# A change to a kernel

A Trainium2 kernel in raw Bass. Each change is traced through the code before it is run; then its result is given, and at the end why.

## The inputs

From the reference program:

~~~python
D_MODEL = 1024
BATCH = 1
SEQ = 256
DEPTH = 1
D_MIX = D_MODEL
ATTN_HEAD_DIM = 64
ATTN_HEADS = (D_MIX // 2) // ATTN_HEAD_DIM
ATTN_WIDTH = ATTN_HEADS * ATTN_HEAD_DIM
DILATED_PATTERNS = ((128, 1), (512, 4), (2048, 16))
ALIBI_MAX_BIAS = 8.0
HGRN_KEY_DIM = 128
HGRN_VAL_DIM = 128
HGRN_HEADS = (D_MIX - ATTN_WIDTH) // HGRN_VAL_DIM
HGRN_WIDTH = HGRN_HEADS * HGRN_VAL_DIM
HGRN_FDIM = HGRN_HEADS * HGRN_KEY_DIM
HGRN_CHUNK = 64
IN_SPLITS = (ATTN_WIDTH, ATTN_WIDTH, ATTN_WIDTH, HGRN_FDIM, HGRN_FDIM, HGRN_FDIM, HGRN_WIDTH, HGRN_WIDTH)
D_IN = 3 * ATTN_WIDTH + 3 * HGRN_FDIM + 2 * HGRN_WIDTH
N_EXPERTS = 16
CAPACITY_FACTOR = 2
D_FF_EXPERT = D_MODEL
NORM_EPS = 1e-6
NEG_INF = -1e30
HEAD_DIM = 64
D_RWKV = D_MODEL // 2
RWKV_HEADS = D_RWKV // HEAD_DIM
DECAY_LORA = 64
ICL_LORA = 64
GATE_LORA = 128
RWKV_GN_EPS = 64e-5
D_MOBA = D_MODEL // 2
MOBA_HEADS = D_MOBA // HEAD_DIM
MOBA_BLOCK = 256
MOBA_TOPK = 3
MOBA_Q_CHUNK = 32
D_SSM = D_MODEL // 2
def setup_inputs(seed=0):
    out = dict(first_inputs(seed))
    for name, value in second_inputs(seed + 1).items():
        if name != "x":
            out[name + "_2"] = value
    return out
def setup_inputs(seed=0):
    import zlib
    import numpy as np
    out = dict(_drawn_inputs(seed))
    spreads = {}
    factors = {'attn_q_norm_w': 5.498,
     'attn_k_norm_w': 5.786,
     'hgrn_lb_fwd': 4.572,
     'hgrn_lb_bwd': 6.532,
     'hgrn_out_norm_w': 3.288,
     'norm2_w': 2.838,
     'rwkv_w2_2': 5.016,
     'rwkv_a0_2': 8.0,
     'rwkv_k_k_2': 37.032,
     'rwkv_k_a_2': 5.346,
     'rwkv_ln_w_2': 34.56,
     'rwkv_ln_b_2': 64.0,
     'ssm_a_re_2': 200.0,
     'ssm_glu_b_2': 58.331,
     'gate_b_2': 4.498,
     'router_group_b_2': 19.154,
     'router_expert_b_2': 17.732,
     'ln2_b_2': 2.735,
     'ssm_a_im_2': 53.736,
     'ssm_b_re_2': 57.872,
     'ssm_b_im_2': 64.0,
     'ssm_c_re_2': 64.0,
     'ssm_c_im_2': 64.0,
     'ssm_log_dt_2': 46.176}
    for name, (base, spread) in spreads.items():
        noise = np.random.default_rng([zlib.crc32(name.encode()), seed]).standard_normal(out[name].shape)
        drawn = base * np.exp(spread * noise) if base else spread * noise
        out[name] = jnp.asarray(drawn.astype(out[name].dtype))
    for name, factor in factors.items():
        out[name] = (out[name] * factor).astype(out[name].dtype)
    return out
~~~

## The kernel

This version passes the check below. Parts that the changes do not touch are left out, as marked.

~~~python
from contextlib import ExitStack
import numpy as np
import concourse.bass as bass
from concourse import mybir
F32 = mybir.dt.float32
ALU = mybir.AluOpType
ACT = mybir.ActivationFunctionType
AXX = mybir.AxisListType.X
P = 128
SEQ = 256
NT = SEQ // P
DM = 1024
KD = DM // P
# ... lines 14 to 16 left out
E1, CAP, FF1 = 16, 32, 1024
# ... lines 18 to 23 left out
SLOTS, UNIT = 6, 4096
# ... lines 25 to 32 left out
    parts, at = [], {}
# ... lines 34 to 72 left out
LATE_VECTORS = [("ln1_w", 8), ("ln1_b", 8), ("ln1_w_by_eight", 8), ("ln1_b_by_eight", 8)]
ROW_VECTORS = [("out_norm_w", 128), ("router_b", 36), ("mu", 1536), ("w0", HW), ("a0", HW), ("k_k", HW),
# ... lines 75 to 91 stand in the diff
    "rw_scaled": ("hg_ms", 1), "rw_T": ("hg_rows", 1), "rw_products_out": ("hg_out", 2),
    "rw_inv": ("o1_out0", 4), "rw_xv_out": ("n2_ms", 1), "rw_state": ("n2_rows", 2), "rw_x": ("n2_T", 3),
    "rw_y": ("r_max", 2), "rw_gn_ms": ("r_aff", 1), "rw_y_rows": ("r_slots", 1), "rw_out": ("r_chosen", 2),
    "mb_rows": ("r_gated", 1), "pt_out0": ("r_xin", 10), "pu_out1": ("n1_squares", 2),
    "pr_out0": ("n1_sd", 1), "pm_out0": ("da_sd", 1),
    "glu_sigmoid": ("da_exp", 8), "rw_lora_act": ("da_probsT", 8),
# ... lines 98 to 104 stand in the diff
    "l1_mean": ("b2_T", 2), "l1_var": ("pu_out0", 1), "l1_out": ("ssm_bT", 1), "x2_T": ("ssm_rotated", 8),
    "r2_gmax": ("ssm_scanned", 8), "r2_emax": ("ssm_y", 4), "r2_chosen": ("ssm_gelu_inner", 1),
# ... lines 107 to 115 left out
class Stage:
    def __init__(self, tensor=None, vector=None, scalar=None, gpsimd=None, sync=None, done=None, held=(),
                 mag=None, v=None, y=None, parts=None):
        self.parts = parts
        self.tensor, self.vector, self.scalar, self.gpsimd, self.sync = tensor, vector, scalar, gpsimd, sync
        self.done, self.held, self.mag, self.v, self.y = done, held, mag, v, y
# ... lines 122 to 127 left out
    return Stage(tensor=whole(tensor), vector=whole(vector), scalar=whole(scalar),
                 parts=(tensor, vector, scalar), **other)
def take_turns(eng, order, **named):
    programs = {letter: program(eng) for letter, program in named.items()}
    for which in order + "".join(letter * 99 for letter in named):
        next(programs[which], None)
# ... lines 134 to 169 left out
def two_blocks(nc, D, const_at, stop=99):
# ... lines 171 to 173 left out
    def inc(name):
        while name in shared:
            name = shared[name][0]
        if name not in sems:
            sems[name] = ctx.enter_context(nc.semaphore(name))
        return sems[name]
    def count(name, n):
        base, first = 0, name
        while name in shared:
            base += shared[name][1]
            name = shared[name][0]
        return inc(first), n + base
    with ctx:
        TOTAL = 52800
        arena = ctx.enter_context(nc.sbuf_tensor("arena", [P, TOTAL], F32))
        psum = ctx.enter_context(nc.psum_tensor("psum", [P, 8, 512], F32))
        ring = [arena[:, s * UNIT:(s + 1) * UNIT] for s in range(SLOTS)]
# ... lines 191 to 217 left out
            return bass.AP(tensor=D["rows"].tensor, offset=a, ap=[[0, P], [1, b - a]])
# ... lines 219 to 227 left out
        ident = const("ident")
        places2 = ctx.enter_context(nc.sbuf_tensor("places2", [1, TRIPLES + 2], mybir.dt.int32))
        x_sb = cols.take("x", NT * DM).rearrange("p (t d) -> p t d", t=NT)
        def bank(b, n=512):
            return psum[:, b, 0:n]
# ... lines 233 to 251 left out
        U_E1 = len(first_units)
        U_B2 = U_E1 + UNITS_E1
# ... lines 254 to 263 left out
        U_SSM, U_RWKV, U_LORA, U_GLU, U_GATE, U_UP, U_OUT2 = (U_B2 + x for x in (0, 1, 4, 7, 9, 15, 18))
        U_MOBA = [U_B2 + x for x in (5, 6, 8)]
        U_END = U_B2 + len(b2)
        def slot_number(u):
            if u < U_E1:
                return u % A_SLOTS
            if u < U_B2:
                return e1_order[u - U_E1]
            return b2_order[(u - U_B2) % B2_SLOTS]
        def slot_loads(s):
# ... lines 274 to 280 stand in the diff
            return ring[slot_number(u)][:, 0:k * n].rearrange("p (k n) -> p k n", k=k)
        def unit_ready(eng, u):
            loads = sum(slot_number(v) == slot_number(u) for v in range(u + 1))
            eng.wait_ge(*count(f"slot_loaded{slot_number(u)}", 16 * loads))
        def load_unit(sp, u, unit):
            src, k, n = unit
            before = [v for v in range(u) if slot_number(v) == slot_number(u)]
# ... lines 288 to 293 stand in the diff
            sp.dma_start(vec_sb, D["vectors"][:, 0:n_vec]).then_inc(inc("first_loaded"), 16)
            load_unit(sp, 0, first_units[0])
            sp.dma_start(const_sb[:, STAYS:], D["consts"][:, STAYS:n_const]).then_inc(inc("const_loaded"), 16)
            sp.dma_start(rows_a, row_source("out_norm_w", "router_b")).then_inc(inc("const_loaded"), 16)
            sp.dma_start(w_router.rearrange("p (k e) -> p k e", k=KD), D["w_router"].rearrange("k p e -> p k e"))\
              .then_inc(inc("router_loaded"), 16)
            for u, unit in enumerate(first_units[1:], 1):
                load_unit(sp, u, unit)
        def norm_turned(tag, src, out, weight, scratch, ones, diagonal, spread):
            ss, sd, rs = tiny(2), tiny(2), tiny(2)
            def scalar(act):
# ... lines 305 to 307 left out
                act.wait_ge(*count("x_loaded", 16))
# ... lines 309 to 314 left out
            def tensor(pe):
                pe.wait_ge(*count("first_loaded", 32))
                pe.wait_ge(*count("x_loaded", 16))
                for j in range(KD // 2):
                    for k in (2 * j, 2 * j + 1):
                        for t in range(NT):
                            mm = pe.transpose(bank(j)[:, (k % 2) * SEQ + t * P:(k % 2) * SEQ + (t + 1) * P],
                                              src[:, t, k * P:(k + 1) * P], ident)
                    mm.then_inc(inc(tag + "_turned"), 1)
                pe.wait_ge(*count(tag + "_rows", NT))
                pe.matmul(bank(7, SEQ), ones, diagonal, start=True, stop=True).then_inc(inc(tag + "_spread"), 1)
            def vector(dve):
# ... lines 327 to 339 left out
                for j in range(KD // 2):
                    dve.wait_ge(*count(tag + "_turned", j + 1))
                    for k in (2 * j, 2 * j + 1):
                        last = dve.scalar_tensor_tensor(out[:, k], bank(j)[:, (k % 2) * SEQ:(k % 2 + 1) * SEQ], weight[:, k:k + 1],
# ... lines 344 to 359 left out
        def project(tag, lhs, ready, jobs, lanes=2, v_copy=None, a_copy=None, after=(), places=(0, 1, 2, 3), by_k=None):
# ... lines 361 to 363 left out
            def tensor(pe):
                pe.wait_ge(*count(*ready))
                for sem, n in after:
                    pe.wait_ge(*count(sem, n))
                finished = 0
                for j, (u, kind, sub, n, kt, out) in enumerate(jobs):
                    w = slot(u, kt, n)
                    unit_ready(pe, u)
                    if j >= n_places:
                        pe.wait_ge(*count(f"{tag}_out{(j - n_places) % lanes}", (j - n_places) // lanes + 1))
                    b = bank(places[j % n_places])
                    blocks = [(b[:, 0:n], None)] if kind == "tok" else \
                        [(b[:, e * SEQ:(e + 1) * SEQ], (2 * sub + e) * P) for e in range(2)]
                    for o, c in blocks:
# ... lines 378 to 383 stand in the diff
                            else:
                                mm = pe.matmul(o, w[:, k, c:c + P], lhs[:, k, :],
                                               start=(k == 0), stop=(k == kt - 1))
                            if finished:
                                mm.then_inc(inc("units_used"), 1)
                                finished = 0
                            if kind == "tok" and k == kt // 2 - 1 or kind == "T" and k == kt - 1 and c // P % 2 == 0:
                                yield
                    mm.then_inc(inc(tag + "_product"), 1)
                    finished = j + 1 == len(jobs) or jobs[j + 1][0] != u
                    if j + 1 < len(jobs):
                        yield
                pe.wait_ge(*count(tag + "_product", len(jobs)))
                pe.sem_inc(inc("units_used"), 1)
# ... lines 398 to 405 left out
            return in_parts(tensor, lambda dve: copies(dve, 0, v_copy), lambda act: copies(act, 1, a_copy),
                         done=[(f"{tag}_out{n}", (len(jobs) + lanes - 1 - n) // lanes) for n in range(lanes)])
# ... lines 408 to 417 left out
        def attention_by_pairs(tag, src, inputs_done, out, mask, norm, qkT=None, banks_free=(), out_banks=(7, 7), second_free=(),
# ... lines 419 to 441 left out
            def prepare(dve):
# ... lines 443 to 449 left out
                for t in range(NT):
                    v = qk[:, t].rearrange("p (h d) -> p h d", d=HD)
                    last = dve.tensor_tensor(v, v, along(sd[:, 16 * t:16 * t + 16], HD, 2), ALU.mult)
# ... lines 453 to 531 left out
            def softmax(dve):
                step = vchain(dve)
                def bias(h):
# ... lines 535 to 546 left out
                    for t, c in both:
                        last = dve.scalar_tensor_tensor(s[:, t, c], dist[:, t, c], -2.0 ** -(h + 1),
# ... lines 549 to 654 left out
        def hgrn():
# ... lines 656 to 705 left out
                pe.sem_inc(inc("units_used"), 1)
# ... lines 707 to 754 left out
            def gates(dve):
                step = vchain(dve)
                for j in range(6):
                    dve.wait_ge(*count("hg_sigmoids", j + 1))
                    two = slice(512 * (j % 2), 512 * (j % 2) + 512)
                    if j < 2:
                        dve.wait_ge(*count("hg_projected", j + 1))
                        last = dve.tensor_tensor(qs[:, two], raw(j), sig[:, two], ALU.mult)
# ... lines 763 to 778 left out
            def levels(dve):
                step = vchain(dve)
                dve.wait_ge(*count("const_loaded", 32))
                for l in range(7):
                    n = 1 << l
                    for half, number in halves(l):
                        dve.wait_ge(*count("hg_level", number))
                        part = slice(half * (512 >> l), (half + 1) * (512 >> l))
# ... lines 787 to 791 left out
                        for arr, lower, upper in ((q2, t_b[:, :, 1], t_f[:, :, 0]), (k2, t_f[:, :, 1], t_b[:, :, 0])):
                            for u, other in ((0, lower), (1, upper)):
                                v = arr[:, u, 512 * half:512 * half + 512].rearrange("p (j u i) -> p j u i", u=2, i=n)[:, :, u]
                                last = dve.tensor_tensor(v, v, along(other, n, 2), ALU.mult)
# ... lines 796 to 805 left out
            def spots(dve):
# ... lines 807 to 811 left out
                for r, s, c in at:
                    last = dve.tensor_tensor(score[r, :, s, c:c + 32], score[r, :, s, c:c + 32], along(eye[r], GH, 1), ALU.mult)
                step(last)
                for r, s, c in at:
                    last = dve.tensor_tensor(score[r, :, s, c:c + 32], score[r, :, s, c:c + 32], nearv[r, :, s], ALU.add)
                last.then_inc(inc("hg_score"), 1)
            def rows(dve):
# ... lines 819 to 873 left out
            def products(pe):
# ... lines 875 to 884 left out
                for sem, n in proj2.done:
                    pe.wait_ge(*count(sem, n))
# ... lines 887 to 907 left out
        gated, crossed = h2[:, 0], h2[:, 1]
# ... lines 909 to 914 stand in the diff
            pe.matmul(b[:, 0:n], ident, along(ident, n // P, 1), start=True, stop=True)
        def out_and_route():
            aff = tiny(NT * E1).rearrange("p (t e) -> p t e", t=NT)
# ... lines 918 to 930 left out
            def project_first(pe):
# ... lines 932 to 953 left out
            def tensor(pe):
# ... lines 955 to 977 left out
                pe.sem_inc(inc("units_used"), 2)
# ... lines 979 to 1002 left out
                for half in range(2):
                    for j in range(4):
                        gather(pe, 4 * half + j, bank(2 + half)[:, j * P:(j + 1) * P], slice(0, first))
                    pe.wait_ge(*count("r_gathered", half + 1))
            def gather(pe, k, o, slots):
                for t in range(NT):
                    mm = pe.matmul(o, h2[:, t, k * P:(k + 1) * P], by_tile[:, t, slots], start=(t == 0), stop=(t == NT - 1))
                if slots.start or k % 4 == 3:
                    mm.then_inc(inc("r_gathered"), 1)
            def gather_other(pe, k):
# ... lines 1013 to 1017 left out
            def take_other(dve, k):
                dve.wait_ge(*count("r_gathered", 2 + k + 1))
                dve.tensor_scalar(xin[:, FIRST:E1, k], bank(6 + k % 2)[:, 0:others].rearrange("p (e c) -> p e c", c=CAP),
                                  vec["norm2_w_by_four"][:, k:k + 1], None, ALU.mult).then_inc(inc("r_xin"), 1)
            def turn_gated(pe, n):
                src = (gated, crossed)[n // 2].rearrange("p (t c) -> p t c", t=NT)
                pe.wait_ge(*count(("r_gated", "r_gated_crossed")[n // 2], 1))
                if n == 3:
                    pe.wait_ge(*count("r_gated_T", 1))
                for g in range(2):
                    for t in range(NT):
# ... lines 1029 to 1034 stand in the diff
                               bank((5, 6, 7, 5)[n]).rearrange("p (g s) -> p g s", g=2), ACT.Copy).then_inc(inc("r_gated_T"), 1)
            def scalar(act):
                def square(n, t, c):
                    act.activation(h2[:, t, c], x_sb[:, t, c], ACT.Square, scale=DM ** -0.5, accum_out=squares[:, n:n + 1])\
                       .then_inc(inc("n2_squares"), 1)
                    act.wait_ge(*count("n2_squares", n + 1))
                def rows(t):
# ... lines 1042 to 1062 left out
            def weights_first(dve):
                dve.wait_ge(*count("router_loaded", 16))
                dve.tensor_tensor(wr, wr, along(vec["norm2_w"], E1, 2), ALU.mult).then_inc(inc("r_weighted"), 1)
            def vector(dve):
                step = vchain(dve)
                def add_out(t, c):
                    dve.wait_ge(*count("o1_product", 2 * t + c + 1))
                    part = x_sb[:, t, 512 * c:512 * (c + 1)]
# ... lines 1071 to 1119 left out
                for half in range(2):
                    dve.wait_ge(*count("r_gathered", half + 1))
# ... lines 1122 to 1125 left out
            def gate(dve):
                dve.wait_ge(*count("r_gathered", 2 + KD))
                dve.tensor_tensor(gated.rearrange("p (a c) -> p a c", c=CAP), chosen.rearrange("p (a c) -> p a c", c=CAP),
                                  along(aff.rearrange("p t e -> p (t e)"), CAP, 2), ALU.mult).then_inc(inc("r_gated"), 1)
            def gpsimd(pool):
# ... lines 1131 to 1133 left out
                pool.wait_ge(*count("r_gathered", 2 + KD))
                for h in range(2):
                    for e in range(2):
                        c = slice(CAP * e, CAP * e + CAP)
# ... lines 1138 to 1151 stand in the diff
            def sync(sp):
                for e in range(E1):
                    for j, (name, half) in enumerate(weights):
# ... lines 1155 to 1162 left out
                        if before:
                            sp.wait_ge(*count("units_used", before[-1] + 1))
                        src = D[name][e, 512 * half:512 * half + 512, :].rearrange("(p k) n -> p k n", p=P)
                        if u < U_B2 - 1:
                            sp.dma_start(slot(u, 4, DM), src).then_inc(inc(f"slot_loaded{slot_number(u)}"), 16)
                        else:
                            sp.dma_start(slot(u, 4, DM)[:, 0:2], src[:, 0:2]).then_inc(inc(f"slot_loaded{slot_number(u)}"), 16)
                            sp.dma_start(slot(u, 4, DM)[:, 2:4], src[:, 2:4]).then_inc(inc("last_loaded"), 16)
            def tensor(pe):
                def combine(g):
                    pe.wait_ge(*count("r_gated_T", 4))
                    for j in range(4):
                        n, t = j // 2, j % 2
                        if t == 0:
# ... lines 1177 to 1185 stand in the diff
                        for half in range(2):
                            if e == 0 and which == 0:
# ... lines 1188 to 1190 left out
                            for j in range(4):
                                k = 4 * half + j
                                for c, n in enumerate(QUARTERS):
                                    mm = pe.matmul(ps[32 * c:32 * c + 32], xin[:, e, k], w[:, j, 256 * n:256 * n + 256],
                                                   start=(k == 0), stop=(k == KD - 1))
                                    if k == 0 and c == 0 and (which or e % 4):
                                        mm.then_inc(inc("units_used"), 1)
# ... lines 1198 to 1203 stand in the diff
                        pe.wait_ge(*count("r_xin", 2 + KD))
                        for n in range(3):
                            turn_gated(pe, n)
                    pe.wait_ge(*count("e1_hid", e + 1))
                    by_four = hid.rearrange("p (q j) -> p j q", j=4)
                    for c in range(4):
                        for r in (slice(0, 64), slice(64, 128)):
                            mm = pe.matmul(turned_ps[r, 64 * c:64 * c + 64], by_four[r, c], ident[r, r], start=True, stop=True)
                            if c == 0 and r.start == 0:
# ... lines 1213 to 1224 stand in the diff
                                               w[:, j, 512 * n:512 * n + 512],
                                               start=(half == 0 and j == 0), stop=(half == 1 and j == 3))
# ... lines 1227 to 1235 stand in the diff
                    act.wait_ge(*count("e1_gate", e + 1))
                    act.activation(hid, gate_ps, ACT.Sigmoid).then_inc(inc("e1_sigmoid"), 1)
                    if e == 3:
                        for n in range(3):
                            copy_gated(act, n)
                    act.wait_ge(*count("e1_turned", e + 1))
# ... lines 1242 to 1250 stand in the diff
                for e in range(E1):
                    dve.wait_ge(*count("e1_sigmoid", e + 1))
# ... lines 1253 to 1255 left out
                    dve.tensor_tensor(hid, hid, up_ps, ALU.mult).then_inc(inc("e1_hid"), 1)
                    for k in beside.get(e, ()):
# ... lines 1258 to 1270 stand in the diff
        cols.release("slot7", "slot8", "slot9")
        def ssm_setup():
# ... lines 1273 to 1280 left out
            def scalar(act):
                act.wait_ge(*count("first_loaded", 32))
# ... lines 1283 to 1286 left out
            def vector(dve):
                step = vchain(dve)
                dve.wait_ge(*count("first_loaded", 32))
# ... lines 1290 to 1306 left out
                step(dve.tensor_scalar(v["half"], v["y"], 0.5, 1.5707963, ALU.mult, ALU.min))
                step(dve.tensor_scalar(v["half"], v["half"], -1.5707963, None, ALU.max))
# ... lines 1309 to 1332 left out
        def ssm_tables():
# ... lines 1334 to 1339 left out
            def gpsimd(pool):
# ... lines 1341 to 1381 left out
                pool.sem_inc(inc("ssm_tables"), 1)
# ... lines 1383 to 1389 left out
        ssm_tab = ssm_tables()
        cols.release(*moe1.held, "ssm_tmp")
# ... lines 1392 to 1398 stand in the diff
                    sp.dma_start(late_sb, D["vectors"][:, n_vec:]).then_inc(inc("late_loaded"), 16)
# ... lines 1400 to 1433 stand in the diff
        jobs = [(U_RWKV + c, "tok", t, 512, KD, rkv[:, t, 512 * c:512 * (c + 1)]) for c in range(3) for t in range(NT)]
        jobs += [(U_LORA, "T", 0, 256, KD, lora_z[:, :, 1:SEQ + 1])]
        proj_rkv = project("pr", x1T, ("b2_T", 2), jobs, places=(6, 7), **by_scalar)
        def ssm():
# ... lines 1438 to 1446 left out
            def tensor(pe):
                pe.wait_ge(*count("ssm_tables", 1))
                pe.wait_ge(*count("pu_out0", 1))
                pe.wait_ge(*count("pu_out1", 1))
                for r, src in enumerate((bb_re, bb_im)):
                    for q in range(4):
                        mm = pe.transpose(bank(r)[:, q * P:(q + 1) * P], src[:, q * P:(q + 1) * P], ident)
                    mm.then_inc(inc("ssm_b_turned"), 1)
                yield
                pe.wait_ge(*count("ssm_bT", 1))
                def drive(s):
                    if s >= 2:
                        pe.wait_ge(*count("ssm_rotated", s - 1))
                    for r in range(2):
                        for i in range(2):
                            tile = 2 * s + i
                            rows = slice(32 * (tile % 4), 32 * (tile % 4) + 32)
                            mm = pe.matmul(bank(2 * (s % 2) + i)[:, r * SEQ:(r + 1) * SEQ], bT[rows, r, tile // 4],
                                           uT[rows, tile // 4], start=True, stop=True)
                    mm.then_inc(inc("ssm_driven"), 1)
                def emit(q):
                    pe.wait_ge(*count("ssm_products", 2 * q + 2))
                    if q >= 2:
                        pe.wait_ge(*count("ssm_y", q - 1))
                    for n, c in enumerate((c_re, nc_re, nc_im, nc_im)):
                        for i in range(4):
                            tile = 4 * q + i
                            o = bank(4 + q % 2)[32 * i:32 * i + 32, 0:SEQ]
                            mm = pe.matmul(o, c[:, 32 * tile:32 * tile + 32],
                                           prs[i // 2][:, n, (i % 2) * SEQ:(i % 2 + 1) * SEQ],
                                           start=(n == 0), stop=(n == 3))
                    mm.then_inc(inc("ssm_emitted"), 1)
                for s in range(HB):
                    drive(s)
                    yield
                    if s and s % 2 == 0:
                        emit(s // 2 - 1)
                        yield
                emit(3)
                yield
            def vector(dve):
# ... lines 1488 to 1492 left out
                dve.tensor_copy(bT.rearrange("p r q s -> p (r q s)"), banks(0, 2)).then_inc(inc("ssm_bT"), 1)
# ... lines 1494 to 1497 left out
                for s in range(HB):
# ... lines 1499 to 1509 left out
                    dve.tensor_tensor(ts_[:, 1], re, sn, ALU.mult).then_inc(inc("ssm_rotated"), 1)
# ... lines 1511 to 1513 left out
                    for r in range(2):
                        for i in range(2):
                            tile = 2 * s + i
                            part = x[:, r, i]
# ... lines 1518 to 1528 left out
                dve.tensor_tensor(inner, inner, y, ALU.mult).then_inc(inc("ssm_gelu_inner"), 1)
# ... lines 1530 to 1588 left out
        def rwkv():
# ... lines 1590 to 1621 left out
            y_sb = tok("y")
# ... lines 1623 to 1791 left out
                    for w, b0, sem in ((0, 0, "rw_x1"), (1, 4, "rw_y1")):
# ... lines 1793 to 1853 left out
            def vector(dve):
# ... lines 1855 to 1890 left out
                for j in range(8):
                    dve.wait_ge(*count("rw_turned", j + 1))
                    which, half = j // 2, j % 2
# ... lines 1894 to 1991 left out
            def tensor(pe):
                pe.wait_ge(*count("rw_y", NCH))
                for i, (place, b, y, ready, j) in enumerate(jobs):
                    if j == 0:
                        unit_ready(pe, U_UP + place)
                        pe.wait_ge(*count(*ready))
                    if i >= 2:
                        pe.wait_ge(*count("mg_out", i - 1))
                    w = slot(U_UP + place, 4, DM)
                    for e in range(2):
                        d = 2 * j + e
                        for k in range(4):
                            if place == 2 and d == 0 and k == 3:
                                pe.wait_ge(*count("mb_out", 4))
                            mm = pe.matmul(bank(2 + i % 2)[:, e * SEQ:(e + 1) * SEQ], w[:, k, d * P:(d + 1) * P], y[:, k],
                                           start=(k == 0), stop=(k == 3))
                            if place and j == 0 and e == 0 and k == 0:
                                mm.then_inc(inc("units_used"), 1)
                        if e == 0:
                            yield
                    mm.then_inc(inc("mg_products"), 1)
                    if i + 1 < len(jobs):
                        yield
                pe.wait_ge(*count("mg_products", len(jobs)))
                pe.sem_inc(inc("units_used"), 1)
# ... lines 2017 to 2070 left out
        def out_and_norm():
# ... lines 2072 to 2124 left out
                pe.sem_inc(inc("units_used"), 1)
# ... lines 2126 to 2139 left out
            def vector(dve):
# ... lines 2141 to 2145 left out
                def add_out(t, c):
                    dve.wait_ge(*count("o2_product", 2 * t + c + 1))
                    part = x_sb[:, t, 512 * c:512 * (c + 1)]
# ... lines 2149 to 2163 left out
                def rows():
# ... lines 2165 to 2206 left out
        def route2():
# ... lines 2208 to 2221 left out
            def tensor(pe):
                keep_busy(pe, bank(6), 512)
                pe.wait_ge(*count("r2_gmax", 1))
                keep_busy(pe, bank(6), 512)
                pe.wait_ge(*count("r2_emax", 1))
                keep_busy(pe, bank(6), 384)
                pe.wait_ge(*count("r2_chosen", 1))
                for t in range(NT):
                    mm = pe.transpose(bank(5)[0:E2, t * P:(t + 1) * P], er[:, t], ident)
                mm.then_inc(inc("r2_er_turned"), 1)
                keep_busy(pe, bank(6), 512)
                pe.wait_ge(*count("r2_ranks", 1))
                pe.matmul(bank(4)[0:1, 0:E2], rank[0:E2, SEQ - 1:SEQ], ident[0:E2, 0:E2], start=True, stop=True)\
                  .then_inc(inc("r2_counts"), 1)
                keep_busy(pe, bank(6), 128)
                pe.wait_ge(*count("r2_local", 1))
                for t in range(NT):
                    mm = pe.transpose(bank(7)[:, t * E2:(t + 1) * E2], er_T[0:E2, t * P:(t + 1) * P], ident[0:E2, 0:E2])
                mm.then_inc(inc("r2_turned_back"), 1)
                keep_busy(pe, bank(6), 256)
                pe.wait_ge(*count("l1_rows", 1))
                pe.wait_ge(*count("l1_rows1", 1))
                pe.wait_ge(*count("r2_picks", 1))
                for k in range(KD):
                    mm = gather2(pe, k, bank(k // 2)[:, (k % 2) * P:(k % 2 + 1) * P], chosen2[0])
                    if k % 2:
                        mm.then_inc(inc("r2_gathered"), 1)
# ... lines 2249 to 2329 left out
            def rows(dve):
# ... lines 2331 to 2343 left out
        class Finish:
# ... lines 2345 to 2360 left out
            def rows(self, dve):
# ... lines 2362 to 2374 left out
        def experts2():
# ... lines 2376 to 2389 left out
            y_sb = arena[:, a0:a0 + DM]
# ... lines 2391 to 2488 left out
            def tensor(pe):
# ... lines 2490 to 2599 left out
                def many(pe):
                    def unit(pe, g, u, last):
                        pair, sub, q = of_unit(g, u)
                        done = g * R + (u + 1)
# ... lines 2604 to 2625 left out
            def scalar(act):
# ... lines 2627 to 2656 left out
                def many(act):
                    def unit(act, g, u, last):
                        done = g * R + (u + 1)
# ... lines 2660 to 2669 left out
            def vector(dve):
# ... lines 2671 to 2707 left out
                def many(dve):
                    def unit(dve, g, u, last):
                        pair, sub, q = of_unit(g, u)
                        done = g * R + (u + 1)
# ... lines 2712 to 2727 left out
        def store(sp):
            for t in range(NT):
                for n in range(2):
                    c = slice(512 * n, 512 * n + 512)
                    sp.wait_ge(*count("l2_out", 2 * t + n + 1))
                    sp.dma_start(D["out"][t * P:(t + 1) * P, c], x_sb[:, t, c]).then_inc(inc("out_stored"), 16)
# ... lines 2734 to 2743 left out
        def _(pe):
# ... lines 2745 to 2747 left out
            take_turns(pe, "pppp" + "llp" * 8, p=proj1.parts[0], l=level_products)
            take_turns(pe, "aaaa" + "hh" + "ta" + "ta" + "ta" + "ta" + "tt" + "txt" + "hh" + "txtx" + "txtx" + "ttxt" + "xt",
                       a=proj2.parts[0], t=attention1.parts[0], h=hgrn_products, x=routing.parts[5])
# ... lines 2751 to 2757 stand in the diff
            glu_proj.tensor(pe)
            take_turns(pe, "gr" + "ggr" + "g" * 7 + "r" + "ggr" + "gr" * 6 + "r" + "gr" + "grrgr" * 3 + "gggggg" + "t" + "mm" + "t" + "r" + "mmtm" + "ttmtmm" + "ttmttmm" + "ttmtmm" + "ttmt",
# ... lines 2760 to 2832 left out
def kernel(**inputs):
# ... lines 2834 to 2855 left out
    rows = {
# ... lines 2857 to 2889 left out
~~~

## The check

Each version is built for the chip and then run in the instruction-level simulator with its race detector on. The run must end, and the outputs must be finite and agree with the reference within bounds. A version can fail by a data race, a semaphore race, a deadlock, NaN or inf, wrong values, a read of memory that it has not written, or a refusal by the build. The simulator fills memory that was never written with NaN and refuses most reads of bytes that still belong to an earlier tile.

## Change 1, to the kernel above

~~~diff
--- before.py
+++ after.py
@@ -75,17 +75,17 @@
                ("k_a", HW), ("r_k", HW), ("gn_w", HW), ("gn_b", HW), ("ln1_w", DM), ("ln1_b", DM),
                ("ln2_w", DM), ("ln2_b", DM)]
 SHARED = {
-    "l1_rows1": ("l1_sd", 2),
+    "l1_rows1": ("l1_sd", 2), "u_half_loaded": ("x_loaded", 16),
     "rw_D_turned": ("n1_spread", 1), "e1_y1": ("n1_ones", 1), "rw_DT_odd": ("e1_y1", 4), "e1_y": ("n1_root_ready", 1),
     "b2_turned": ("n1_turned", 4), "r_round": ("p1_product", 6), "pu_product": ("r_round", 5),
     "n2_T_third": ("p2_product", 4), "ssm_b_turned": ("n2_T_third", 1),
-    "ssm_driven": ("da_turned", 4), "pr_product": ("da_scores", 8), "ssm_emitted": ("da_probs_turned", 8),
+    "alone_products": ("da_turned", 4), "ssm_driven": ("alone_products", 4), "pr_product": ("da_scores", 8), "ssm_emitted": ("da_probs_turned", 8),
     "pm_product": ("da_weighed", 4), "pg_product": ("hg_level_used", 16), "rw_lora_out": ("hg_o", 2),
     "rw_cum": ("hg_turned", 2), "rw_turned": ("o1_product", 4), "rw_products": ("n2_turned", 4),
     "rw_W": ("r_logits", 2), "rw_DW": ("r_aff_turned", 1), "rw_WD": ("r_slots_turned", 1),
-    "rw_xv": ("r_gathered", 10), "rw_x1": ("r_gated_turned", 4), "b2_T": ("n1_ms", 1),
-    "pu_out0": ("n1_rows", 2), "ssm_bT": ("n1_T", 4), "ssm_rotated": ("p1_out0", 6),
-    "ssm_scanned": ("da_ms", 1), "ssm_y": ("da_rows", 2), "ssm_gelu_inner": ("p2_out0", 4),
+    "rw_xv": ("r_gathered", 10), "rw_x1": ("r_gated_turned", 5), "b2_T": ("n1_ms", 1),
+    "pu_out0": ("n1_rows", 2), "alone_y": ("n1_T", 4), "ssm_bT": ("alone_y", 1), "alone_y1": ("p1_out0", 6), "ssm_rotated": ("alone_y1", 1),
+    "alone_added": ("da_ms", 1), "ssm_scanned": ("alone_added", 4), "ssm_y": ("da_rows", 2), "ssm_gelu_inner": ("p2_out0", 4),
     "ssm_gelu": ("da_T", 4), "pg_out0": ("da_biased", 8), "glu_out": ("da_max", 8),
     "rw_lora": ("da_probs", 8), "rw_pre": ("da_out", 4), "rw_decay": ("hg_lb_less_max", 1),
     "rw_bonus": ("hg_level", 16), "rw_cum_before": ("hg_score", 1),
@@ -98,7 +98,7 @@
     "rw_gate": ("hg_lb_exp", 1), "rw_post": ("hg_sigmoids", 6), "rw_sd": ("hg_k_pairs", 10),
     "rw_exp": ("hg_score_copied", 4), "rw_W_out": ("hg_o_copied", 1), "rw_u_out": ("hg_gate", 1),
     "rw_y2_out": ("hg_sd", 1), "rw_gn_sd": ("n2_squares", 4), "pn_out0": ("n2_sd", 1),
-    "pt_out1": ("r_exp", 1), "mb_exp": ("r_gated_T", 4), "x2_turned": ("b2_turned", 4),
+    "pt_out1": ("r_exp", 1), "mb_exp": ("r_gated_T", 5), "x2_turned": ("b2_turned", 4),
     "r2_logits": ("pu_product", 2), "r2_er_turned": ("ssm_b_turned", 2), "r2_counts": ("ssm_driven", 8),
     "r2_turned_back": ("pr_product", 7), "r2_gathered": ("ssm_emitted", 4), "m2_in": ("pm_product", 10),
     "m2_turned": ("pg_product", 4), "m2_down": ("rw_lora_out", 3), "m2_combined": ("rw_cum", 1),
@@ -274,7 +274,7 @@
             return 16 * sum(slot_number(v) == s for v in range(U_END))
         for s, old in enumerate((6, 7, 8, 9, 1, 2)):
             shared[f"m2_in_loaded{s}"] = (f"slot_loaded{old}", slot_loads(old))
-        for s, old in enumerate((("x_loaded", 16), ("first_loaded", 32), ("router_loaded", 16), ("ssm_bc_loaded", 16),
+        for s, old in enumerate((("u_half_loaded", 16), ("first_loaded", 32), ("router_loaded", 16), ("ssm_bc_loaded", 16),
                                  ("last_loaded", 16), ("slot_loaded0", slot_loads(0)))):
             shared[f"m2_down_loaded{s}"] = old
         def slot(u, k, n):
@@ -288,6 +288,11 @@
             if before:
                 sp.wait_ge(*count("units_used", before[-1] + 1))
             sp.dma_start(slot(u, k, n), src).then_inc(inc(f"slot_loaded{slot_number(u)}"), 16)
+        def load_in_halves(sp, u, unit):
+            src, k, n = unit
+            sp.wait_ge(*count("units_used", max(v for v in range(u) if slot_number(v) == slot_number(u)) + 1))
+            sp.dma_start(slot(u, k, n)[:, 0:k // 2], src[:, 0:k // 2]).then_inc(inc(f"slot_loaded{slot_number(u)}"), 16)
+            sp.dma_start(slot(u, k, n)[:, k // 2:k], src[:, k // 2:k]).then_inc(inc("u_half_loaded"), 16)
         def load_inputs(sp):
             sp.dma_start(x_sb, D["x"].rearrange("(t p) d -> p t d", p=P)).then_inc(inc("x_loaded"), 16)
             sp.dma_start(const_sb[:, 0:STAYS], D["consts"][:, 0:STAYS]).then_inc(inc("first_loaded"), 16)
@@ -378,6 +383,8 @@
                         for k in range(kt):
                             if by_k and j == 0 and c == 0 and k % 2 == 0:
                                 pe.wait_ge(*count(*by_k(k)))
+                            if by_k and j == 0 and c == 0 and k == kt // 2:
+                                pe.wait_ge(*count("u_half_loaded", 16))
                             if kind == "tok":
                                 mm = pe.matmul(o, lhs[:, k, sub * P:(sub + 1) * P], w[:, k, :],
                                                start=(k == 0), stop=(k == kt - 1))
@@ -909,6 +916,7 @@
         gated_T = ring[6][:, 0:1024].rearrange("p (g s) -> p g s", g=4)
         gated_T2 = ring[6][:, 1024:2048].rearrange("p (g s) -> p g s", g=4)
         y_of_four = ring[6][:, 2048:3072]
+        alone_gated_T, alone_y = ring[6][:, 3072:3328], ring[6][:, 3328:3584]
         xin = xin.rearrange("p (e k c) -> p e k c", e=E1, k=KD)
         FIRST = 4
         def keep_busy(pe, b, n):
@@ -1029,6 +1037,15 @@
                         c = (2 * (n % 2) + g) * P
                         mm = pe.transpose(bank((5, 6, 7, 5)[n])[:, g * SEQ + t * P:g * SEQ + (t + 1) * P], src[:, t, c:c + P], ident)
                 mm.then_inc(inc("r_gated_turned"), 1)
+            def turn_alone(pe):
+                src = gated.rearrange("p (t c) -> p t c", t=NT)[:, :, (E1 - 1) * CAP:E1 * CAP]
+                for t in range(NT):
+                    for q in range(4):
+                        mm = pe.matmul(bank(7)[q * CAP:(q + 1) * CAP, t * P:(t + 1) * P], src[:, t], ident, start=True, stop=True)
+                mm.then_inc(inc("r_gated_turned"), 1)
+            def copy_alone(act):
+                act.wait_ge(*count("r_gated_turned", 5))
+                act.activation(alone_gated_T, bank(7)[:, 0:SEQ], ACT.Copy).then_inc(inc("r_gated_T"), 1)
             def copy_gated(act, n):
                 act.wait_ge(*count("r_gated_turned", n + 1))
                 act.activation((gated_T, gated_T2)[n // 2][:, 2 * (n % 2):2 * (n % 2) + 2],
@@ -1138,14 +1155,20 @@
                         last = pool.tensor_tensor(o[:, :, 1 - h, c], i[:, :, h, c], along(w[:, :, h, e], CAP, 2), ALU.mult)
                 last.then_inc(inc("r_gated_crossed"), 1)
             return Stage(tensor=tensor, vector=vector, scalar=scalar, gpsimd=gpsimd,
-                         parts=(gather_other, take_other, turn_gated, copy_gated, gate, project_first, weights_first))
+                         parts=(gather_other, take_other, turn_gated, copy_gated, gate, project_first, weights_first,
+                                turn_alone, copy_alone))
         routing = out_and_route()
+        def turned_x(k):
+            return bank(3 + k // 2)[:, (k % 2) * SEQ:(k % 2 + 1) * SEQ]
         def experts1():
             y_sb = y_of_four
             hid_T4 = hid_T.rearrange("p (c n m) -> p c n m", c=4, n=2)
             gate_ps, up_ps, turned_ps, y_ps = bank(0, 256), bank(1, 256), bank(2), banks(3, 2)
             QUARTERS = (0, 2, 1, 3)
             gather_other, take_other, turn_gated, copy_gated, gate_all = routing.parts[0:5]
+            turn_alone, copy_alone = routing.parts[7:9]
+            ALONE = E1 - 1
+            ends_group = lambda e: e % 4 == 3 and e != ALONE or e == ALONE - 1
             weights = [("w_expert_gate", 0), ("w_expert_gate", 1), ("w_expert_up", 0), ("w_expert_up", 1),
                        ("w_expert_down", 0), ("w_expert_down", 1)]
             beside = {0: range(0, 3), 1: range(3, 6), 2: range(6, KD)}
@@ -1177,9 +1200,33 @@
                             pe.wait_ge(*count(("e1_y", "e1_y1")[n], g + 1))
                         if 4 * g + j >= 2:
                             pe.wait_ge(*count("e1_added", 4 * g + j - 1))
-                        pe.matmul(bank(5 + j % 2), (gated_T, gated_T2)[n][:, g, t * P:(t + 1) * P],
-                                  y_sb[:, 512 * n:512 * n + 512], start=True, stop=True)\
-                          .then_inc(inc("e1_combined"), 1)
+                        rows = (slice(0, P),)
+                        if g == ALONE // 4:
+                            rows = ((slice(0, 96),), (slice(64, P), slice(0, 32)))[n]
+                        for r in rows:
+                            mm = pe.matmul(bank(5 + j % 2), (gated_T, gated_T2)[n][r, g, t * P:(t + 1) * P],
+                                           y_sb[r, 512 * n:512 * n + 512], start=(r == rows[0]), stop=(r == rows[-1]))
+                        mm.then_inc(inc("e1_combined"), 1)
+                def turn_rest(pe):
+                    pe.wait_ge(*count("e1_added", E1))
+                    for k in range(KD):
+                        for t in range(NT):
+                            pe.matmul(turned_x(k)[:, t * P:(t + 1) * P], x_sb[:, t, k * P:(k + 1) * P], ident,
+                                      start=(k % 2 == 0 and t == 0), stop=False)
+                def down_alone(pe):
+                    u = U_E1 + 6 * ALONE + 4
+                    for half in range(2):
+                        unit_ready(pe, u + half)
+                        w = slot(u + half, 4, DM)
+                        for j in range(4):
+                            if half == 1 and j == 2:
+                                pe.wait_ge(*count("last_loaded", 16))
+                            for q in range(4):
+                                mm = pe.matmul(bank(7)[32 * q:32 * q + 32, 0:256], hid_T4[:, j, half], w[:, j, 256 * q:256 * q + 256],
+                                               start=(half == 0 and j == 0), stop=(half == 1 and j == 3))
+                        mm.then_inc(inc("units_used" if half == 0 else "e1_down"), 1)
+                    pe.wait_ge(*count("e1_down", E1))
+                    pe.sem_inc(inc("units_used"), 1)
                 for e in range(E1):
                     u = U_E1 + 6 * e
                     for which, (ps, sem) in enumerate(((gate_ps, "e1_gate"), (up_ps, "e1_up"))):
@@ -1198,6 +1245,8 @@
                                     if k == 3 and c == 3:
                                         mm.then_inc(inc("units_used"), 1)
                         mm.then_inc(inc(sem), 1)
+                        if e == ALONE and which == 0:
+                            turn_rest(pe)
                     for k in beside.get(e, ()):
                         gather_other(pe, k)
                     if e == 3:
@@ -1213,12 +1262,13 @@
                                 mm.then_inc(inc("units_used"), 1)
                     mm.then_inc(inc("e1_turned"), 1)
                     pe.wait_ge(*count("e1_hid_T", e + 1))
+                    if e == ALONE:
+                        down_alone(pe)
+                        break
                     for half in range(2):
                         unit_ready(pe, u + 4 + half)
                         w = slot(u + 4 + half, 4, DM)
                         for j in range(4):
-                            if u + 4 + half == U_B2 - 1 and j == 2:
-                                pe.wait_ge(*count("last_loaded", 16))
                             for n in range(2):
                                 at = 32 * ((e + 2 * n) % 4)
                                 mm = pe.matmul(y_ps[at:at + 32, 512 * n:512 * n + 512], hid_T4[:, j, half],
@@ -1227,9 +1277,12 @@
                         mm.then_inc(inc("units_used" if half == 0 else "e1_down"), 1)
                     if e == 3:
                         turn_gated(pe, 3)
+                    if e == 4:
+                        turn_alone(pe)
                     if e % 4 == 3:
                         pe.wait_ge(*count("e1_down", e + 1))
                         pe.sem_inc(inc("units_used"), 1)
+                    if ends_group(e):
                         combine(e // 4)
             def scalar(act):
                 for e in range(E1):
@@ -1242,9 +1295,11 @@
                     act.activation(hid_T, turned_ps[:, 0:256], ACT.Copy).then_inc(inc("e1_hid_T"), 1)
                     if e == 3:
                         copy_gated(act, 3)
+                    if e == 4:
+                        copy_alone(act)
                     if e == GIVEN_UP // 6:
                         ssm_tab.scalar(act)
-                    if e % 4 == 3:
+                    if ends_group(e):
                         act.wait_ge(*count("e1_down", e + 1))
                         act.activation(y_sb[:, 0:512], y_ps[:, 0:512], ACT.Copy).then_inc(inc("e1_y"), 1)
             def vector(dve):
@@ -1258,13 +1313,16 @@
                         take_other(dve, k)
                     if e == 2:
                         gate_all(dve)
-                    if e % 4 == 3:
+                    if ends_group(e):
                         dve.wait_ge(*count("e1_down", e + 1))
                         dve.tensor_copy(y_sb[:, 512:1024], y_ps[:, 512:1024]).then_inc(inc("e1_y1"), 1)
                         for j in range(4):
-                            dve.wait_ge(*count("e1_combined", e - 3 + j + 1))
+                            dve.wait_ge(*count("e1_combined", 4 * (e // 4) + j + 1))
                             part = x_sb[:, j % 2, 512 * (j // 2):512 * (j // 2) + 512]
                             dve.tensor_tensor(part, part, bank(5 + j % 2), ALU.add).then_inc(inc("e1_added"), 1)
+                dve.wait_ge(*count("e1_down", E1))
+                dve.tensor_copy(alone_y[:, 0:P], bank(7)[:, 0:P]).then_inc(inc("alone_y"), 1)
+                dve.tensor_copy(alone_y[:, P:2 * P], bank(7)[:, P:2 * P]).then_inc(inc("alone_y1"), 1)
             return Stage(tensor=tensor, vector=vector, scalar=scalar, sync=sync,
                          held=("e1_hid", "slot6", "xin"))
         moe1 = experts1()
@@ -1392,7 +1450,7 @@
         def load_block2(sp, load_early_experts):
             for n, unit in enumerate(b2):
                 if n == B2_SLOTS:
-                    sp.wait_ge(*count("r_gated_T", 4))
+                    sp.wait_ge(*count("r_gated_T", 5))
                     sp.dma_start(const_sb[:, STAYS:], D["consts"][:, STAYS:n_const]).then_inc(inc("const_again"), 16)
                     sp.wait_ge(*count("e1_down", E1))
                     sp.dma_start(w_router2, D["w_router_2"].rearrange("(k p) e -> p k e", p=P)).then_inc(inc("late_loaded"), 16)
@@ -1400,34 +1458,53 @@
                 if U_B2 + n == U_OUT2:
                     sp.wait_ge(*count("rw_out", 2))
                     load_early_experts(sp)
+                if n == 0:
+                    load_in_halves(sp, U_B2, unit)
+                    continue
                 load_unit(sp, U_B2 + n, unit)
         x1T = cols.take("x1T", KD * SEQ).rearrange("p (k s) -> p k s", k=KD)
         def turn_x1():
             def tensor(pe):
-                for j in range(KD // 2):
-                    pe.wait_ge(*count("e1_added", E1 - 2 + 2 * (j // 2)))
-                    for k in (2 * j, 2 * j + 1):
-                        for t in range(NT):
-                            mm = pe.transpose(bank(j)[:, (k % 2) * SEQ + t * P:(k % 2) * SEQ + (t + 1) * P],
-                                              x_sb[:, t, k * P:(k + 1) * P], ident)
-                    mm.then_inc(inc("b2_turned"), 1)
+                pe.wait_ge(*count("r_gated_T", 5))
+                for half, sem in enumerate(("alone_y", "alone_y1")):
+                    pe.wait_ge(*count(sem, 1))
+                    for q in range(4):
+                        r = slice(32 * q, 32 * q + 32)
+                        mm = pe.matmul(turned_x(2 * q + half), alone_y[r, half * P:(half + 1) * P], alone_gated_T[r],
+                                       start=False, stop=(half == 1))
+                        if half:
+                            mm.then_inc(inc("b2_turned"), 1)
+            def products_by_tokens(pe):
+                for q in range(4):
+                    pe.wait_ge(*count(*copied(2 * q)))
+                    r = slice(32 * q, 32 * q + 32)
+                    for t in range(NT):
+                        mm = pe.matmul(bank(3 + q)[:, t * SEQ:(t + 1) * SEQ], alone_gated_T[r, t * P:(t + 1) * P], alone_y[r],
+                                       start=True, stop=True)
+                    mm.then_inc(inc("alone_products"), 1)
+                    if q % 2:
+                        yield
             def vector(dve):
                 for j in (0, 2):
                     dve.wait_ge(*count("b2_turned", j + 1))
-                    dve.tensor_copy(x1T[:, 2 * j:2 * j + 2], bank(j).rearrange("p (k s) -> p k s", k=2))\
+                    dve.tensor_copy(x1T[:, 2 * j:2 * j + 2], bank(3 + j).rearrange("p (k s) -> p k s", k=2))\
                        .then_inc(inc("b2_T"), 1)
+                for q in range(4):
+                    dve.wait_ge(*count("alone_products", q + 1))
+                    part = x_sb[:, :, 256 * q:256 * q + 256]
+                    dve.tensor_tensor(part, part, bank(3 + q).rearrange("p (t n) -> p t n", t=NT), ALU.add)                       .then_inc(inc("alone_added"), 1)
             def scalar(act):
                 for j in (1, 3):
                     act.wait_ge(*count("b2_turned", j + 1))
-                    act.activation(x1T[:, 2 * j:2 * j + 2], bank(j).rearrange("p (k s) -> p k s", k=2), ACT.Copy)\
+                    act.activation(x1T[:, 2 * j:2 * j + 2], bank(3 + j).rearrange("p (k s) -> p k s", k=2), ACT.Copy)\
                        .then_inc(inc("b2_T1"), 1)
             def copied(k):
                 return (("b2_T", "b2_T1")[k // 2 % 2], k // 4 + 1)
-            return Stage(tensor=tensor, vector=vector, scalar=scalar, done=copied)
+            return Stage(tensor=tensor, vector=vector, scalar=scalar, done=copied, parts=(products_by_tokens,))
         turn3 = turn_x1()
         uT = cols.take("uT", 4 * SEQ, top=True).rearrange("p (c s) -> p c s", c=4)
         proj_u = project("pu", x1T, ("b2_T", 1),
-                         [(U_SSM, "T", s, 512, KD, uT[:, 2 * s:2 * s + 2]) for s in range(2)], places=(4, 5), by_k=turn3.done)
+                         [(U_SSM, "T", s, 512, KD, uT[:, 2 * s:2 * s + 2]) for s in range(2)], places=(0, 1), by_k=turn3.done)
         half_ring = arena[:, 0:(SLOTS - B2_SLOTS) * UNIT]
         rkv = half_ring[:, 0:3072].rearrange("p (t c) -> p t c", t=NT)
         lora_z = cols.take("lora_z", 2 * (SEQ + 1)).rearrange("p (e s) -> p e s", e=2)
@@ -2751,7 +2828,7 @@
             routing.tensor(pe)
             moe1.tensor(pe)
             turn3.tensor(pe)
-            proj_u.tensor(pe)
+            take_turns(pe, "uxuxuu", u=proj_u.parts[0], x=turn3.parts[0])
             beside_rwkv = one_after_other(proj_qkv2.parts[0], proj_gates_tail.parts[0])(pe)
             take_turns(pe, "abab" + "aabaabaa" + "bbaabaa" + "bbaabcc" + "bb" + "cccc" + "b" + "ccc", a=proj_rkv.parts[0],
                        b=ssm_scan.parts[0], c=lambda pe: (next(beside_rwkv) for _ in range(9)))
~~~

### Trace

1. The hunks in order.
 - SHARED: `u_half_loaded`, `alone_products`, `alone_y`, `alone_y1`, `alone_added` enter the chains; `r_gated_turned` and `r_gated_T` go from 4 to 5.
 - `m2_down_loaded0` now follows `u_half_loaded`.
 - `load_in_halves` splits a weight unit over two DMAs.
 - `project` waits on `u_half_loaded` at `k == kt // 2`.
 - `alone_gated_T`, `alone_y`: `ring[6]` columns 3072..3584.
 - `turn_alone`, `copy_alone`: bank 7.
 - `experts1`: groups end at e = 3, 7, 11, 14; `combine` row slices; `turn_rest` on banks 3 to 6; `down_alone` on bank 7.
 - Vector and scalar: `ends_group`, two `alone_y` copies.
 - `load_block2`: wait for 5, unit 0 in halves.
 - `turn_x1`: accumulates onto banks 3 to 6; `products_by_tokens` reuses banks 3 to 6; DVE adds them into `x_sb`.
 - `proj_u` moves to banks 0 and 1.
 - PE block: `take_turns(pe, "uxuxuu", ...)`.

2. Semaphore bases. `u_half_loaded` follows 16 of `x_loaded`, so its wait is for 32; `m2_down_loaded0` starts from 32. `alone_products` 4 follows `da_turned` 4, and `ssm_driven` is based on it. `alone_added` increments four times, matching its 4; `alone_y` and `alone_y1` once each. `turn_alone` gives the fifth `r_gated_turned` and `copy_alone` the fifth `r_gated_T`. The printed sums agree.

3. Half loads. `load_in_halves` gives `slot_loaded` 16 once, so `unit_ready` counts hold. The first product reading k = 4 is job 0, c = 0, after `pe.wait_ge(*count("u_half_loaded", 16))`. Could that wait stall an early projection? It needs `by_k` and `c == 0`; for "tok" blocks c is `None`. The only printed `by_k` is on `proj_u`, where the wait belongs.

4. Units used. At e = 14 no `sem_inc` follows the down product; at e = 15, which = 0, `e % 4` is 3, so the k = 0 product increments for it. `down_alone` increments once after half 0 and once after `e1_down` 16. The total is the old total.

5. Group 3. `at = 32 * ((e + 2 * n) % 4)`: for n = 0, e = 12, 13, 14 give 0, 32, 64, so rows 0..95; for n = 1 they give 64, 96, 0, so rows 64..127 and 0..31. The slices match. `e1_combined` waits at e = 14 are for 13..16 and `e1_added` ends at 16. For n = 1 two row ranges accumulate into one bank. The Trainium skill's PSUM page warns of different row tiles of one tiling mode meeting in one bank and quadrant; here the ranges are 64 and 32 rows, so that measurement does not settle this pair. It remains an open risk.

6. `turn_alone` at e = 4 writes bank 7. Earlier readers: `take_other` (e ≤ 2) and `copy_gated` n = 2; `combine(0)` made PE wait for `r_gated_T` 4. Each [32, 128] product lands at quadrant q, columns t·128. `down_alone` writes bank 7 after `e1_hid_T` 16, which ScalarE issues long after `copy_alone`; the skill calls that queue strict FIFO. Closed.

7. `turn_rest` waits for `e1_added` 16, so DVE has left banks 5 and 6; `combine(3)` had waited for both reads of banks 3 and 4. k even, t = 0 has `start=True`, clearing a bank's bits; the other three products of that bank overwrite where bits are clear, as the PSUM page describes. No printed write touches banks 3 to 6 until `turn_x1`, whose `start=False` products add. Chunk k = 2q + half takes `alone_y` rows 32q, columns half·128; that matches quarter q of `w[:, j, 256 * q:...]`. Values agree.

8. `ring[6]` is released with `moe1.held`, while `alone_y` is read later. Does `x1T` land on columns 3072..3584? The allocator's lines are left out, so this cannot be decided.

9. `products_by_tokens`: q = 0 writes bank 3 after `copied(0)` = `b2_T` 1; q = 1 bank 4 after `b2_T1` 1; q = 3 bank 6 after `b2_T1` 2. The earlier contents have been read by then. Closed.

10. Who reads those banks next, and who overwrites them? DVE runs `dve.wait_ge(*count("alone_products", q + 1))` and adds `bank(3 + q)`; for q = 3 that is bank 6, ending in `alone_added` 4. No printed PE line waits on `alone_added`. PE after q = 3: "uxuxuu" leaves two `u` turns, i.e. job 1 of `proj_u` on bank 1, a wait on `pu_product` 2 (PE's own), and a `sem_inc`. With two jobs and two places, `j >= n_places` never holds, so no `pu_out` wait occurs.

11. Next comes `take_turns(pe, "abab" ...)`, whose first letter is `a`, `proj_rkv`. It waits `("b2_T", 2)`; DVE gave that with its second `tensor_copy`, before the four additions. `unit_ready(U_RWKV)` waits for a weight load, gated in `load_unit` by PE's `units_used`. The printed call has no `after`. Job 0 has `places=(6, 7)`, so `pe.matmul(o, ...)` writes bank 6 from k = 0, four products before the first yield.

12. Does turn `b` close it? `ssm` tensor waits for `pu_out0`, plausibly behind the DVE additions, but `b` runs only after those four products. Later banks are covered: `drive(1)` on bank 3 follows `ssm_bT`, which DVE issues after its additions. Bank 6 alone is uncovered. The only hidden piece is `by_scalar`, whose name and single `pr_out0` lane point to copy choices, not to a wait.

13. So PE's write of bank 6 and DVE's read of bank 6 for q = 3 have no ordering semaphore. The PSUM page says TensorE writing while VectorE reads the same bank and quadrant is a collision, which the hardware does not arbitrate. DVE has four 512-element PSUM additions to finish while PE has about sixteen 256-column products in between, so overlap is plausible; the missing order holds on every schedule.

14. Ranking: the unordered bank 6 pair is met first and needs no unseen line. The row ranges of step 5 and the placement of step 8 are only possible faults. The forecast is a data race reported on PSUM bank 6.

Verdict before the run: it fails with a data race (chance of passing: 12 in 100).

### Result

The version failed with a data race.

~~~text
PsumBankConflict: PSUM bank conflict (core 0): PE WRITE(psum) and the earlier DVE READ(psum) both use PSUM bank 6, partitions 0-31, and nothing orders them: the earlier instruction is DVE instruction #365 and engine PE is only synchronized with DVE instructions through #361.
Prior Instruction I-8293 : DVE TensorTensor wait:S[da_turned]>=8 out=[dt.float32@arena_set+30522:[[52800, 128], [1024, 2], [1, 256]]] in=[dt.float32@arena_set+30522:[[52800, 128], [1024, 2], [1, 256]], dt.float32@psum_set+3072:[[4096, 128], [1, 512]]] op=AluOpType.add  update:S[da_ms]++1
Current Instruction I-3022 :  PE Matmult wait:S[slot_loaded4]>=240 out=[dt.float32@psum_set+3072:[[4096, 128], [1, 512]]] in=[dt.float32@arena_set+16384:[[52800, 128], [1, 512]], dt.float32@arena_set+31802:[[52800, 128], [1, 128]]] start_tensor_calc=True stop_tensor_calc=False tile_size=(128, 128) tile_position=(0, 0) 
~~~

## Trying a fix

Steps 10 to 13 found it: DVE instruction #365 is the q = 3 addition (`da_turned` 8 is `alone_products` 4), and 3072 is 6 · 512, bank 6. I-3022 is the first `proj_rkv` product. PE must wait for `alone_added` 4 before `proj_rkv`.

~~~diff
--- before.py
+++ after.py
@@ -2830,4 +2830,5 @@
             turn3.tensor(pe)
             take_turns(pe, "uxuxuu", u=proj_u.parts[0], x=turn3.parts[0])
+            pe.wait_ge(*count("alone_added", 4))
             beside_rwkv = one_after_other(proj_qkv2.parts[0], proj_gates_tail.parts[0])(pe)
             take_turns(pe, "abab" + "aabaabaa" + "bbaabaa" + "bbaabcc" + "bb" + "cccc" + "b" + "ccc", a=proj_rkv.parts[0],
~~~

The new wait orders all four DVE reads of banks 3 to 6 before any later PE product. Every `alone_products` increment is issued before it, so no deadlock should follow, and `count` gives `da_ms` 5 without changing a total. The later `ssm_scanned` increments likely follow the wait through `drive`. The main risk is a second fault hidden so far, such as the placement of `alone_y` in the released `ring[6]`. Chance of passing: 82 in 100.

The patched version passed the check.

The run bears out that the missing order was PE behind the DVE additions, of which the message names the bank 6 read; the patched version was not run on a chip. The wait cures the fault and gives up the overlap of `proj_rkv` with the four additions. The first product there already needs the fourth addition, so the count is no larger than needed. The `after` argument of `project` would be another place. The forecast's words on `ssm_scanned` guess at left-out lines.

## Why change 1 failed

The rule that decides is in the Trainium skill's PSUM page: a TensorE write and a VectorE read on one bank and quadrant collide without arbitration, and the read can return wrong data. A chip is therefore exposed whenever the two overlap (not run).

The lines of `proj_rkv` were safe before the change: nothing printed read bank 6 between the `e1_added` additions and job 0, and the old `turn_x1` waited for 16 of those.

The trace in hindsight. Steps 10 to 13 decided it. The reasons for step 14's ranking do not hold. `combine(3)` of step 5 and the `x1T` copies of step 8 come before the bank 6 pair in program order, so a fault in either could have been met before it; the run reported neither. The claim that the pair needs no unseen line is false, since step 12 leans on the left-out `by_scalar`. The forecast itself stands, and the counts hold: `u_half_loaded` 32, sixteen products after q = 3, four before the first yield.

Step 12 rested on left-out lines: the contents of `by_scalar`, and the DVE program order behind "Later banks are covered". The message settles the first for bank 6, since it shows PE without the order. Step 8 could not be decided from the print; the passing run of the patched version reports no overlap. Step 5's doubt, row ranges 64 to 127 and 0 to 31 accumulating into one bank, is also in the patched version. The simulator accepted it, which settles nothing for the chip.

To carry over. When a change adds a late PSUM reader on another engine, follow the matmul queue to the next writer of each of those banks and find a wait that orders the write after that read, on the read's own semaphore or on one whose increment is ordered after the read; a wait on an earlier instruction of the same engine does not cover it.
